# A change to a kernel

A Trainium2 kernel in raw Bass. Each change is traced through the code before it is run; then its result is given, and at the end why.

## The inputs

From the reference program:

~~~python
D_MODEL = 1024
BATCH = 1
SEQ = 512
DEPTH = 1
MLA_HEADS = 8
MLA_NOPE = 64
MLA_ROPE = 32
MLA_V = 64
MLA_QK = MLA_NOPE + MLA_ROPE
MLA_Q_RANK = 384
MLA_KV_RANK = 256
ROPE_THETA = 10000.0
NSA_HEADS = 8
NSA_KV_HEADS = 2
NSA_GROUP = NSA_HEADS // NSA_KV_HEADS
NSA_HEAD_DIM = 64
N_BRANCH = 3
CMP_BLOCK = 32
CMP_STRIDE = 16
CMP_HIDDEN = 128
SEL_BLOCK = 64
SEL_TOP_N = 16
WINDOW = 512
FORCE_SCORE = 1e4
REL_BUCKETS = 32
REL_MAX_DIST = 128
D_FF = 4 * D_MODEL
Q_BLOCK = 128
SEL_Q_BLOCK = 64
EPS = 1e-6
MLA_OUT = MLA_HEADS * MLA_V
NSA_OUT = NSA_HEADS * NSA_HEAD_DIM
MIX_WIDTH = MLA_OUT + NSA_OUT
IN_SPLIT_SIZES = (MLA_Q_RANK, MLA_KV_RANK, MLA_ROPE, NSA_HEADS * NSA_HEAD_DIM,
                  2 * N_BRANCH * NSA_KV_HEADS * NSA_HEAD_DIM, N_BRANCH * NSA_HEADS)
D_IN = sum(IN_SPLIT_SIZES)
kernel_name = "hymba_mla_nsa_hybrid_block"
_drawn_inputs = setup_inputs
def setup_inputs(seed: int = 0) -> dict:
    key = jax.random.key(seed)
    ks = jax.random.split(key, 21)
    L = DEPTH
    def nrm(k, shape, scale):
        return jax.random.normal(k, shape, jnp.float32) * scale
    def gain(k, shape):
        return 1.0 + 0.01 * jax.random.normal(k, shape, jnp.float32)
    return {
        "x": nrm(ks[0], (BATCH, SEQ, D_MODEL), 1.0),
        "ln1_g": gain(ks[1], (L, D_MODEL)),
        "w_in": nrm(ks[2], (L, D_MODEL, D_IN), D_MODEL ** -0.5),
        "mla_cq_norm_g": gain(ks[3], (L, MLA_Q_RANK)),
        "mla_ckv_norm_g": gain(ks[4], (L, MLA_KV_RANK)),
        "mla_w_uq": nrm(ks[5], (L, MLA_Q_RANK, MLA_HEADS * MLA_QK), MLA_Q_RANK ** -0.5),
        "mla_w_ukv": nrm(ks[6], (L, MLA_KV_RANK, MLA_HEADS * (MLA_NOPE + MLA_V)), MLA_KV_RANK ** -0.5),
        "mla_q_gain": gain(ks[7], (L, MLA_QK)),
        "mla_k_gain": gain(ks[8], (L, MLA_QK)),
        "nsa_q_gain": gain(ks[9], (L, NSA_HEAD_DIM)),
        "nsa_k_gain": gain(ks[10], (L, N_BRANCH, NSA_HEAD_DIM)),
        "nsa_cmp_pe": nrm(ks[11], (L, 2, CMP_BLOCK, NSA_HEAD_DIM), 0.1),
        "nsa_cmp_w1": nrm(ks[12], (L, 2, CMP_BLOCK * NSA_HEAD_DIM, CMP_HIDDEN), (CMP_BLOCK * NSA_HEAD_DIM) ** -0.5),
        "nsa_cmp_w2": nrm(ks[13], (L, 2, CMP_HIDDEN, NSA_HEAD_DIM), CMP_HIDDEN ** -0.5),
        "rel_bias": nrm(ks[14], (REL_BUCKETS, NSA_HEADS), 0.5),
        "grp_norm_mla": gain(ks[15], (L, MLA_OUT)),
        "grp_norm_nsa": gain(ks[16], (L, NSA_OUT)),
        "w_o": nrm(ks[17], (L, MIX_WIDTH, D_MODEL), MIX_WIDTH ** -0.5),
        "ln2_g": gain(ks[18], (L, D_MODEL)),
        "w_up": nrm(ks[19], (L, D_MODEL, D_FF), D_MODEL ** -0.5),
        "w_down": nrm(ks[20], (L, D_FF, D_MODEL), D_FF ** -0.5),
    }
def setup_inputs(seed=0):
    import zlib
    import numpy as np
    out = dict(_drawn_inputs(seed))
    spreads = {}
    factors = {'ln1_g': 4.749,
     'mla_cq_norm_g': 8.0,
     'mla_ckv_norm_g': 7.623,
     'mla_q_gain': 8.0,
     'mla_k_gain': 8.0,
     'nsa_q_gain': 8.0,
     'nsa_k_gain': 8.0,
     'grp_norm_mla': 8.0,
     'grp_norm_nsa': 8.0,
     'ln2_g': 7.643}
    for name, (base, spread) in spreads.items():
        noise = np.random.default_rng([zlib.crc32(name.encode()), seed]).standard_normal(out[name].shape)
        drawn = base * np.exp(spread * noise) if base else spread * noise
        out[name] = __import__('jax').numpy.asarray(drawn.astype(out[name].dtype))
    for name, factor in factors.items():
        out[name] = (out[name] * factor).astype(out[name].dtype)
    return out
~~~

## The kernel

This version passes the check below. Parts that the changes do not touch are left out, as marked.

~~~python
from contextlib import ExitStack
import concourse.bass as bass
import numpy as np
from concourse import mybir
F32 = mybir.dt.float32
F32R = mybir.dt.float32r
ALU = mybir.AluOpType
ACT = mybir.ActivationFunctionType
AX = mybir.AxisListType
P = 128
D_MODEL, SEQ, D_FF = 1024, 512, 4096
NT = SEQ // P
KD = D_MODEL // P
HEADS = 8
NOPE, ROPE, QK, VD = 64, 32, 96, 64
Q_RANK, KV_RANK = 384, 256
# ... lines 17 to 25 left out
IN_BLOCKS = {
# ... lines 27 to 30 left out
    "cmp": [(_KV, 256), (_KV + 768, 24)],
# ... lines 32 to 35 left out
def weight_pieces():
    out = []
    def add(what, count, width, split=True, first=0):
        out.extend((what, i, width, split) for i in range(first, count))
    add("cq", 4, 2 * BLOCK_COLS["cq"])
    add("ckv", 4, 2 * BLOCK_COLS["ckv"])
    add("uq", Q_RANK // P, HEADS * QK)
    add("nq", 2, 2 * BLOCK_COLS["nq"])
    add("ukv", KV_RANK // P, HEADS * (NOPE + VD))
    add("nq", 4, 2 * BLOCK_COLS["nq"], first=2)
    add("nkv", 4, 2 * BLOCK_COLS["nkv"])
    add("cmp", 4, 2 * BLOCK_COLS["cmp"])
    add("wo", 3, 1024)
    add("w1", 4, 1024, False)
    add("wo", 8, 1024, first=3)
    for half in range(2):
        add(("up", half), UP_HALF, 1024)
        for c in range(2):
            add(("down", half, c), UP_HALF // 2, 1024)
# ... lines 55 to 64 left out
class Signal:
# ... lines 66 to 68 left out
    def mark(self, key=0):
        self.count += self.step
        self.known[self.name, key] = self.count
        return self.sem, self.step
    def at(self, key=0):
        return self.sem, self.known.get((self.name, key), self.step)
UNITS = [("mla", t, h) for t in range(NT) for h in range(HEADS)]
N_MLA = len(UNITS)
for _b, _t in (("sel", 3), ("win", 3), ("sel", 2), ("win", 2), ("cmp", 3), ("sel", 1), ("cmp", 2), ("win", 1), ("cmp", 1),
               ("sel", 0), ("win", 0), ("cmp", 0)):
    UNITS += [(_b, _t, h) for h in range(1 if _b == "cmp" else HEADS)]
OUTS = list(dict.fromkeys(u[0:2] for u in UNITS))
# ... lines 81 to 83 left out
PARTS = [o for o in OUTS if o[0] in ("win", "cmp")]
# ... lines 85 to 94 left out
ROWS = [(b, t) for b in ("nkv", "cmp") for t in range(NT)]
# ... lines 96 to 105 left out
SQUARE_USERS = sorted([(n + 1, 0, key) for n, key in NORM_AT.items()] + [(n, 1, ("mix", 0, t)) for n, t in OT_HI.items()])
# ... lines 107 to 115 left out
DENSE += [("nkv", t) for t in range(NT)] + [("cmp", t) for t in range(NT)]
# ... lines 117 to 131 left out
SPLIT_AFTER, SPLIT_AT_UNIT = {}, {}
# ... lines 133 to 135 left out
for _m, _n in enumerate(SPLITS[RING:]):
# ... lines 137 to 140 left out
    if _what == "wo":
        SPLIT_AT_UNIT.setdefault(N_MLA + WO_SPLIT[PIECES[_n][1]], []).append(_n)
    elif _g == ("wo", 0, NT - 1, 1):
        SPLIT_AT_UNIT.setdefault(N_MLA + 58, []).append(_n)
    elif _g == ("nkv", NT - 1):
        SPLIT_AT_UNIT.setdefault(1 + unit_of(ROWS.index(_g), PIECES[SPLITS[_m]][1]), []).append(_n)
# ... lines 147 to 151 left out
def out_of(n):
    return OUTS.index(UNITS[n][0:2])
# ... lines 154 to 161 left out
def build(nc, a, out, known):
    with ExitStack() as ctx:
# ... lines 164 to 195 left out
        p_buf = place("p_buf", 2 * 512).rearrange("p (b n) -> p b n", b=2)
# ... lines 197 to 273 left out
        den, rden = stat(8 * 4), stat(8 * 4)
# ... lines 275 to 280 left out
        D, T, S, O = banks[0:2], banks[2:4], banks[4:6], banks[6:8]
# ... lines 282 to 295 left out
        squares, copied, turn_hi = signal("squares"), signal("copied"), signal("turn_hi")
        probs, relu_done, a_hi_done = signal("probs"), signal("relu_done"), signal("a_hi_done")
        ot_copied, ot_rest, normed = signal("ot_copied"), signal("ot_rest"), signal("normed")
        act_pt, exp_small = signal("act_pt"), signal("exp_small")
        summed, scaled, turn_lo = signal("summed"), signal("scaled"), signal("turn_lo")
        lows, dve_pt, o_used = signal("lows"), signal("dve_pt"), signal("o_used")
        mixed_last = signal("mixed_last")
        dve_step, x2_done, sq_done, a_lo_done = signal("dve_step"), signal("x2_done"), signal("sq_done"), signal("a_lo_done")
# ... lines 304 to 307 left out
        def bank_of(kind, key):
            return known.get(("bank", kind, key), 0)
# ... lines 310 to 314 left out
        def used_by(n):
            what, i, _, _ = PIECES[n]
            last = {"uq": Q_RANK // P, "ukv": KV_RANK // P, "wo": 2}.get(what, 4)
# ... lines 318 to 321 left out
            if i % last < last - 1:
# ... lines 323 to 326 left out
        def p_of(n):
            if n < N_MLA and n % 4 >= 2:
                return (p_near, p_mid, p_mid, p_far)[UNITS[n][1]][:, n % 4 - 2, :]
            return p_buf[:, n % 2, :]
        def p_last(n):
            return n - 4 if n < N_MLA + 2 else n - 2
        def pt_of(n):
            if n >= N_MLA:
                return pt_buf[:, n % 2, :]
            return pt_half[:, n % 4, :] if UNITS[n][1] < 2 else pt_far[:, n % 4, :]
# ... lines 337 to 350 left out
        def _(sp):
# ... lines 352 to 354 left out
            for n, (what, i, width, split) in enumerate(PIECES):
# ... lines 356 to 360 left out
                if n == X_AGAIN:
                    sp.wait_ge(*scaled.at(("nq", 0)))
                    sp.wait_ge(*mixed.at(N_MLA - 1))
                    sp.wait_ge(*scores.at(UNITS.index(("win", NT - 1, HEADS - 1))))
# ... lines 365 to 377 left out
        def _(pool):
# ... lines 379 to 382 left out
            def rsqrt(key, out_, in_, width, after=None):
                pool.tensor_scalar(in_, in_, 1.0 / width, EPS, ALU.mult, ALU.add).then_inc(*pool_step.mark(("ms", key)))
# ... lines 385 to 388 left out
            for t in range(NT):
                pool.wait_ge(*squares.at(("ln1", t)))
                rsqrt(("ln1", t), rs_ln[:, t:t + 1], ss_ln[:, t:t + 1], D_MODEL)
            pool.dma_start(onehot, a["onehot"]).then_inc(*onehot_in.mark("table"))
            pool.wait_ge(*consts_in.at())
            pool.tensor_scalar(const("g_q"), const("g_q"), -float(QK) ** -0.5, 1.0, ALU.mult, ALU.mult).then_inc(*pool_step.mark("gq"))
            pool.tensor_scalar(const("g_nq"), const("g_nq"), -float(HD) ** -0.5, 1.0, ALU.mult, ALU.mult).then_inc(*pool_step.mark("gnq"))
            pool.wait_ge(*pool_step.at("gq"))
            for name, tab in (("g_q", tab_q), ("g_k", tab_k)):
                g = const(name)
                for n, lo, hi in ((0, 0, NOPE), (NOPE, NOPE, QK), (QK, NOPE + 16, QK), (QK + 16, NOPE, NOPE + 16)):
                    w = hi - lo
                    gain = g[:, lo:hi].unsqueeze(1).to_broadcast([P, NT, w])
                    if n == 0:
                        ins = pool.tensor_scalar(tab[:, :, 0:w], gain, 1.0, 1.0, ALU.mult, ALU.mult)
                    else:
                        ins = pool.tensor_tensor(tab[:, :, n:n + w], gain, rope[:, :, n - NOPE:n - NOPE + w], ALU.mult)
                ins.then_inc(*pool_step.mark(name))
            for c, (b, width) in enumerate((("cq", Q_RANK), ("ckv", KV_RANK))):
                for t in range(NT):
                    pool.wait_ge(*squares.at((b, t)))
                    rsqrt((b, t), rs_c[:, c * NT + t:c * NT + t + 1], ss_c[:, c * NT + t:c * NT + t + 1], width)
            for t in range(NT):
                ins = pool.tensor_scalar(ss_kr[:, t:t + 1], ss_kr[:, t:t + 1], QK * EPS, 1.0, ALU.add, ALU.mult)
            ins.then_inc(*pool_step.mark("kr"))
            def head_rsqrt(name, t):
                b = t % 2
                ss, rs = ss_row[:, 8 * b:8 * b + 8], rs_row[:, 8 * b:8 * b + 8]
                pool.wait_ge(*summed.at((name, t)))
                pool.tensor_tensor(rs, ss, half_neg, ALU.pow).then_inc(*rsqrt_done.mark((name, t)))
            def rotate(name, t):
                tab = tab_q if name == "uq" else tab_k
                row = qk_row[:, t % 2, :].rearrange("p (h n) -> p h n", h=HEADS)
                fin = qk_out.rearrange("p (h n) -> p h n", h=HEADS)
                tmp = rope_t.rearrange("p (h n) -> p h n", h=HEADS)
                i = QK_ROWS.index((name, t))
                if i:
                    pool.wait_ge(*roped.at(QK_ROWS[i - 1]))
                pool.wait_ge(*scaled.at((name, t)))
                for lo, src in ((0, NOPE + 16), (16, NOPE)):
                    sin = tab[:, t, QK + lo:QK + lo + 16].unsqueeze(1).to_broadcast([P, HEADS, 16])
                    ins = pool.tensor_tensor(tmp[:, :, lo:lo + 16], row[:, :, src:src + 16], sin, ALU.mult)
                ins.then_inc(*pool_step.mark(("rot", name, t)))
                pool.wait_ge(*pool_step.at(("rot", name, t)))
                pool.wait_ge(*dve_step.at(("gain", name, t)))
                pool.tensor_tensor(fin[:, :, NOPE:QK], fin[:, :, NOPE:QK], tmp, ALU.add).then_inc(*roped.mark((name, t)))
            pool.wait_ge(*dve_step.at("vec3"))
            pool.dma_start(vec_dram, bias_vec).then_inc(*vec_out.mark())
            head_rsqrt(*QK_ROWS[0])
            for i, key in enumerate(QK_ROWS[:-2]):
                head_rsqrt(*QK_ROWS[i + 1])
                rotate(*key)
            head_rsqrt(*QK_ROWS[-1])
            pool.wait_ge(*vec_out.at())
            pool.wait_ge(*dense_done.at(("ukv", NT - 1, 1)))
            pool.dma_start(bias, bass.AP(vec_dram.tensor, 0, [[1, P], [VEC, HEADS], [1, SEQ]])).then_inc(*bias_in.mark())
            def norm_rsqrt(key):
                j = NORMS.index(key) % 2
                n = 8 if key[0] == "nq" else 4
                pool.wait_ge(*summed.at(key))
                rsqrt(key, rs_row[:, 8 * j:8 * j + n], ss_row[:, 8 * j:8 * j + n], HD)
            def weigh(n):
                kind, t, h = UNITS[n]
                p = p_of(n)[:, 0:(t + 1) * P]
                d = h + 8 * (out_of(n) % 4)
                pool.wait_ge(*dve_step.at(("rden", n)))
                pool.tensor_scalar(p, p, rden[:, d:d + 1], 1.0, ALU.mult, ALU.mult).then_inc(*normed.mark(n))
# ... lines 456 to 466 stand in the diff
                    ot_rsqrt(OT_RS[n])
            pool.wait_ge(*scores.at(N_MLA - 1))
            pool.memset(v_diag, 0.0)
            pool.memset(hid_v, 0.0)
            pool.memset(hid_k, 0.0)
            pool.memset(k_cmp, 0.0).then_inc(*pool_step.mark("zeros"))
            for h in range(HEADS):
                pool.dma_start(bias_ct[32 * (h % 4):32 * (h % 4) + 32, h // 4, :],
                               bass.AP(vec_dram.tensor, h * VEC + NEAR, [[CMP_STRIDE, NC], [1, SEQ]])
                               ).then_inc(*biasc_in.mark(h))
            def mix_row_of(g, t):
                pool.wait_ge(*squares.at(("mix", g, t)))
                at = g * NT + t
                rsqrt(("mix", g, t), rs_mix[:, at:at + 1], ss_mix[:, at:at + 1], 512)
                i = MIXES.index((g, t))
                if (g, t) == (1, 0):
                    return
                if i >= 2:
                    pool.wait_ge(*turned.at(("mix", *MIXES[i - 2])))
                pool.wait_ge(*rsqrt_done.at(("mix", g, t)))
                if i == 0:
                    pool.wait_ge(*dense_done.at(("wo", 0, 0, 1)))
                pool.tensor_scalar(mix_row[:, i % 2, :], o_nsa[:, t % 2, :], rs_mix[:, at:at + 1], 1.0, ALU.mult, ALU.mult).then_inc(*mix_done.mark((g, t)))
            def sum_branches(kind, t):
                if kind == "cmp":
                    pool.wait_ge(*o_summed.at(("win", t)))
                pool.wait_ge(*dve_step.at(("o", kind, t)))
                pool.tensor_tensor(o_nsa[:, t % 2, :], o_nsa[:, t % 2, :], raw_row[:, PARTS.index((kind, t)) % 2, :], ALU.add).then_inc(*o_summed.mark((kind, t)))
            pool.wait_ge(*pair_lo.at(("k", NT - 1)))
            pool.dma_start(gain_ln2, a["gain_ln2"]).then_inc(*gain2_in.mark())
            for n, t in OT_RS.items():
                if n > N_MLA:
                    ot_rsqrt(t)
            pool.wait_ge(*dve_step.at("kc_ss"))
            rsqrt("kc", kc_rs[0:64, :], kc_ss[0:64, :], HD)
            for t in (3, 2):
                sum_branches("win", t)
            for t in (3, 2):
                sum_branches("cmp", t)
                mix_row_of(1, t)
            for kind in ("win", "cmp"):
                sum_branches(kind, 1)
            def ln2_rsqrt(t):
                pool.wait_ge(*squares.at(("ln2", t)))
                rsqrt(("ln2", t), rs_ln[:, t:t + 1], ss_ln[:, t:t + 1], D_MODEL)
            mix_row_of(1, 1)
            ln2_rsqrt(3)
            ln2_rsqrt(2)
            mix_row_of(1, 0)
            ln2_rsqrt(1)
            ln2_rsqrt(0)
        @block.scalar
        def _(act):
            act.dma_start(ident, a["consts"][:, 0:P]).then_inc(*ident_in.mark())
            def split_hi(n):
                m, width = SPLIT_AT[n], PIECES[n][2]
                act.wait_ge(*raw_in[n % RAW].at(n))
                if m >= RING:
                    act.wait_ge(*used_by(SPLITS[m - RING]))
                if PIECES[n][0] == "wo":
                    act.wait_ge(*consts_in.at())
                    for j, gain in enumerate(group_gains(n)):
                        ins = act.activation(w_hi[:, m % RING, 512 * j:512 * j + 512], raw[:, n % RAW, 512 * j:512 * j + 512], ACT.Copy, scale=gain)
# ... lines 530 to 532 left out
            def after(group):
                for n in SPLIT_AFTER.get(group, ()):
                    split_hi(n)
            def to_hi(key, dst, cols, width):
                act.wait_ge(*turned.at(key))
                src = TD[bank_of("T", key)][:, 0:cols * width].rearrange("p (k s) -> p k s", k=cols)
                if key[0] == "mix":
                    src = backwards(src)
                act.activation(dst, src, ACT.Copy).then_inc(*turn_hi.mark(key))
            def ln1_square(t):
                act.wait_ge(*x_in[t].at())
                if t:
                    act.wait_ge(*squares.at(("ln1", t - 1)))
                act.activation(ln_sq, x[:, t, :], ACT.Square, accum_out=ss_ln[:, t:t + 1]).then_inc(*squares.mark(("ln1", t)))
# ... lines 547 to 557 left out
            def cq_out(t):
                key = ("cq", t)
                act.wait_ge(*dense_done.at(key))
                if t:
                    act.wait_ge(*squares.at(("cq", t - 1)))
                act.activation(square[:, 0:Q_RANK], latent_bank(t)[:, 0:Q_RANK], ACT.Square, accum_out=ss_c[:, t:t + 1]).then_inc(*squares.mark(key))
                act.activation(c_row[:, t, 0:Q_RANK], latent_bank(t)[:, 0:Q_RANK], ACT.Copy).then_inc(*copied.mark(key))
            def ckv_out(t):
# ... lines 566 to 568 left out
                act.wait_ge(*squares.at(("ckv", t - 1) if t else ("cq", NT - 1)))
                act.activation(square[:, KV_RANK:KV_RANK + ROPE], bank[:, KV_RANK:KV_RANK + ROPE], ACT.Square, accum_out=ss_kr[:, t:t + 1]).then_inc(*squares.mark(("kr", t)))
                act.activation(square[:, 0:KV_RANK], bank[:, 0:KV_RANK], ACT.Square, accum_out=ss_c[:, NT + t:NT + t + 1]).then_inc(*squares.mark(key))
# ... lines 572 to 605 left out
            for i, (name, t) in enumerate(QK_ROWS):
# ... lines 607 to 615 left out
                for c in range(2):
# ... lines 617 to 619 left out
                    act.activation(sq[:, 4 * c:4 * c + 4, :], src[c][:, :, 0:n], ACT.Square).then_inc(*squares.mark((name, t, c)))
# ... lines 621 to 627 left out
                for m in ROW_SPLITS.get(i, ()):
# ... lines 629 to 637 left out
            def exp_unit(n):
                kind, t, h = UNITS[n]
                nk = 2 * P if kind == "cmp" else (t + 1) * P
# ... lines 641 to 647 left out
                if kind == "cmp":
                    act.activation(p_of(n)[:, 0:nk], s_buf[:, n % 2, 0:nk], ACT.Exp, scale=-1.0).then_inc(*probs.mark(n))
                else:
                    m, d = (h + 8 * out_of(n)) % 16, h + 8 * (out_of(n) % 4)
                    act.activation(p_of(n)[:, 0:nk], s_buf[:, n % 2, 0:nk], ACT.Exp, scale=-1.0,
                                   bias=neg_max[:, m:m + 1], accum_out=den[:, d:d + 1]).then_inc(*probs.mark(n))
            def pt_out(n):
                kind, t, h = UNITS[n]
                nk = 2 * P if kind == "cmp" else (t + 1) * P
# ... lines 657 to 660 left out
            def compress_in(t):
                act.wait_ge(*dense_done.at(("cmp", t)))
                bank = D[bank_of("D", ("cmp", t))]
                act.wait_ge(*scaled.at(("nkv", NT - 2 + t // 2)))
                act.activation(raw_cmp[:, t, :], bank[:, 0:256], ACT.Copy).then_inc(*copied.mark(("raw", t)))
                act.activation(gates[:, t, :], bank[:, 256:280], ACT.Exp, scale=-1.0).then_inc(*copied.mark(("cmp", t)))
            def norm_in(key):
# ... lines 668 to 671 left out
                if b == "nq":
                    act.activation(square.rearrange("p (r n) -> p r n", r=4), n_q[:, :, t * P:(t + 1) * P], ACT.Square).then_inc(*squares.mark(key))
# ... lines 674 to 679 left out
                act.activation(two_b(square), src[:, :, 0, :], ACT.Square).then_inc(*squares.mark(key))
                act.activation(n_v[:, t, :, :], src[:, :, 1, :], ACT.Copy).then_inc(*copied.mark(("nv", t)))
                act.activation(two_b(raw_row[:, t % 2, :]), src[:, :, 0, :], ACT.Copy).then_inc(*copied.mark(key))
            def ot_out(t):
# ... lines 684 to 687 left out
                if square_before(("mix", 0, t)):
                    act.wait_ge(*summed.at(square_before(("mix", 0, t))))
                act.activation(square, O[t % 2], ACT.Square).then_inc(*squares.mark(("mix", 0, t)))
            def pair_his(n):
                if n in PAIR_KEYS:
                    t = PAIR_KEYS[n]
                    cols = slice(t * P, (t + 1) * P)
                    act.wait_ge(*dense_done.at(("cmp", t)))
# ... lines 696 to 700 left out
                if n in PAIR_QUERIES:
                    t = PAIR_QUERIES[n]
                    dst = q_pairs[t]
                    if n >= N_MLA:
                        act.wait_ge(*(scores.at(UNITS.index(("win", 2, HEADS - 1))) if t == 0 else mixed.at(N_MLA - 1)))
# ... lines 706 to 711 left out
            def mla_step(n):
# ... lines 713 to 719 left out
                for m in UNIT_SPLITS.get(n, ()):
# ... lines 721 to 727 left out
            def mix_square(g, t):
                i = MIXES.index((g, t))
                if i:
                    act.wait_ge(*squares.at(("mix", *MIXES[i - 1])))
                else:
                    act.wait_ge(*summed.at(SQUARE_USERS[-1]))
                act.activation(square, o_nsa[:, t % 2, :], ACT.Square, accum_out=ss_mix[:, g * NT + t:g * NT + t + 1]).then_inc(*squares.mark(("mix", g, t)))
            def ln_square(t):
                act.wait_ge(*x2_done.at((1, t, 1)))
                if t < NT - 1:
                    act.wait_ge(*squares.at(("ln2", t + 1)))
                act.activation(ln2_sq, x[:, t, :], ACT.Square, accum_out=ss_ln[:, t:t + 1]).then_inc(*squares.mark(("ln2", t)))
# ... lines 740 to 742 left out
            last = len(UNITS)
            for n in range(last + 6):
                if n - 4 >= 0 and n - 4 < N_MLA and (n - 4) % 2 == 0:
                    pt_out(n - 4)
                if n - 3 >= N_MLA and n - 3 < last and (n - 3) % 2 == 0:
                    pt_out(n - 3)
                if n - 1 >= 0 and n - 1 < last:
# ... lines 750 to 763 left out
                if done >= N_MLA and (done < last) and UNITS[done][0] == "cmp" and UNITS[done][1] > 0:
                    t = UNITS[done][1]
                    act.wait_ge(*o_summed.at(("cmp", t)))
                    mix_square(1, t)
                done = n - 10
                if done >= N_MLA and UNITS[done][0] == "cmp" and UNITS[done][1]:
                    t = UNITS[done][1]
                    to_hi(("mix", 1, t), act_hi[:, 4:8, t * P:(t + 1) * P], 4, P)
                for m in SPLIT_AT_UNIT.get(n, ()):
# ... lines 773 to 778 left out
            act.wait_ge(*o_used.at(("cmp", 0)))
            mix_square(1, 0)
            ln_square(1)
            to_hi(("mix", 1, 0), act_hi[:, 4:8, 0:P], 4, P)
# ... lines 783 to 801 left out
        def _(dve):
# ... lines 803 to 814 left out
            def after(group):
                for n in SPLIT_AFTER.get(group, ()):
                    split_lo(n)
            def to_lo(key, dst, hi, cols):
                dve.wait_ge(*turn_hi.at(key))
                src = TD[bank_of("T", key)][:, 0:cols * P].rearrange("p (k s) -> p k s", k=cols)
                if key[0] == "mix":
# ... lines 822 to 884 left out
            def head_sums(name, t):
                n = QK if name == "uq" else NOPE
                dve.wait_ge(*squares.at((name, t, 1)))
                ss = ss_row[:, 8 * (t % 2):8 * (t % 2) + 8]
                dve.tensor_reduce(ss, qk_sq[:, 0:HEADS * n].rearrange("p (h n) -> p h n", h=HEADS),
                                  AX.X, ALU.add).then_inc(*dve_step.mark(("ss", name, t)))
# ... lines 891 to 893 left out
                if name == "uq":
                    dve.tensor_scalar(ss, ss, 1.0 / QK, EPS, ALU.mult, ALU.add).then_inc(*summed.mark((name, t)))
                else:
                    dve.tensor_scalar(ss, ss, ss_kr[:, t:t + 1], 1.0 / QK, ALU.add, ALU.mult).then_inc(*summed.mark((name, t)))
# ... lines 898 to 919 left out
            for i, key in enumerate(QK_ROWS):
# ... lines 921 to 925 left out
                for m in ROW_SPLITS.get(i + 1, ())[0:2]:
# ... lines 927 to 929 left out
                for m in ROW_SPLITS.get(i + 1, ())[2:]:
                    split_lo(SPLITS[m])
            def low_unit(n):
                kind, t, h = UNITS[n]
# ... lines 934 to 936 left out
                if n >= 2:
                    dve.wait_ge(*probs.at(n - 2))
                if kind == "cmp":
                    s = s_buf[:, b, 0:256]
                    s3 = s.rearrange("p (h c) -> p h c", h=HEADS)
                    nm = neg_max[:, (8 * out_of(n)) % 16:(8 * out_of(n)) % 16 + 8]
                    dve.tensor_tensor(s.rearrange("p (g n) -> p g n", g=2), bank[:, 0:256].rearrange("p (g n) -> p g n", g=2),
                                      bias_c[:, t, :, :], ALU.add).then_inc(*dve_step.mark(("c0", t)))
                    dve.wait_ge(*dve_step.at(("c0", t)))
                    dve.tensor_reduce(nm, s3, AX.X, ALU.min).then_inc(*dve_step.mark(("c1", t)))
# ... lines 947 to 951 left out
                m = (h + 8 * out_of(n)) % 16
                other = const("mask")[:, SEQ - nk:] if kind == "mla" else bias[:, h, SEQ - nk:]
                dve.tensor_tensor_reduce(s_buf[:, b, 0:nk], bank[:, 0:nk], other, 1.0, LEAST, ALU.add, ALU.min,
                                         neg_max[:, m:m + 1]).then_inc(*lows.mark(n))
            def pt_out(n):
                kind, t, h = UNITS[n]
                nk = 2 * P if kind == "cmp" else (t + 1) * P
# ... lines 959 to 962 left out
            def out_row(kind, t):
                m = OUTS.index((kind, t))
                bank = O[m % 2].rearrange("p (h n) -> p h n", h=HEADS)
                d, r = den[:, 8 * (m % 4):8 * (m % 4) + 8], rden[:, 8 * (m % 4):8 * (m % 4) + 8]
                n = max(i for i, u in enumerate(UNITS) if u[0] == kind and u[1] == t)
                dve.wait_ge(*probs.at(n))
                if kind == "cmp":
                    dve.wait_ge(*dve_step.at(("den", t)))
# ... lines 971 to 974 left out
                j = ("cmp", "sel", "win").index(kind)
# ... lines 976 to 983 left out
                else:
# ... lines 985 to 991 left out
                    if t == 0:
                        dve.wait_ge(*dve_step.at(("o", kind, t)))
                        dve.wait_ge(*o_used.at(("sel" if kind == "win" else "win", t)))
                        dve.tensor_tensor(o_nsa[:, t % 2, :], o_nsa[:, t % 2, :], tmp, ALU.add).then_inc(*o_used.mark((kind, t)))
            def nsa_sum(key):
                j = NORMS.index(key) % 2
                n = 8 if key[0] == "nq" else 4
                dve.wait_ge(*squares.at(key))
                dve.tensor_reduce(ss_row[:, 8 * j:8 * j + n], square[:, 0:n * HD].rearrange("p (h n) -> p h n", h=n),
                                  AX.X, ALU.add).then_inc(*summed.mark(key))
# ... lines 1002 to 1018 left out
                    dve.wait_ge(*turned.at(NORMS[i - 2]))
                else:
                    dve.wait_ge(*roped.at(QK_ROWS[-1]))
                if b == "nq" and t == NT - 1:
                    dve.wait_ge(*turned.at((*QK_ROWS[-1], 1)))
                fin = o_nsa[:, j, :]
                if b == "nq":
                    gain = const("g_nq").unsqueeze(1).unsqueeze(1).to_broadcast([P, 2, 4, HD])
                    dve.tensor_tensor(fin.rearrange("p (r g n) -> p g r n", r=4, g=2), row.rearrange("p (g r) n -> p g r n", g=2),
                                      gain, ALU.mult).then_inc(*scaled.mark(key))
                else:
                    gain = const("g_nk")[:, HD:3 * HD].rearrange("p (b n) -> p b n", b=2).unsqueeze(2).to_broadcast([P, 2, 2, HD])
                    dve.tensor_tensor(fin[:, 0:256].rearrange("p (b g n) -> p b g n", b=2, g=2), row.rearrange("p (b g) n -> p b g n", b=2),
                                      gain, ALU.mult).then_inc(*scaled.mark(key))
            def nsa_turned(key):
                b, t = key
                k = 4 if b == "nq" else 2
                dve.wait_ge(*turned.at(key))
                dst = (n_q if b == "nq" else n_k)[:, :, t * P:(t + 1) * P]
                src = TD[bank_of("T", key)][:, 0:k * P].rearrange("p (k s) -> p k s", k=k)
                dve.tensor_copy(dst, backwards(src) if b == "nq" else src).then_inc(*dve_step.mark(("turned", key)))
            def gate_row(t):
                dve.wait_ge(*copied.at(("cmp", t)))
                g = gates[:, t, :]
                dve.tensor_scalar(g, g, 1.0, None, ALU.add).then_inc(*dve_step.mark(("g0", t)))
                dve.wait_ge(*dve_step.at(("g0", t)))
                dve.reciprocal(g, g).then_inc(*dve_step.mark(("g1", t)))
            def pair_los(n):
                if n - 1 in PAIR_KEYS:
                    t = PAIR_KEYS[n - 1]
                    cols = slice(t * P, (t + 1) * P)
                    dve.wait_ge(*pair_hi.at(("k", t)))
                    for g in range(2):
                        ps = slice(64 * g, 64 * g + 64)
                        for half in range(2):
                            ins = dve.tensor_tensor(act_lo[64 * half:64 * half + 64, 4 + g:8:2, cols], n_k[ps, :, cols],
                                                    act_hi[ps, 4 + g:8:2, cols].bitcast(F32), ALU.subtract)
                    ins.then_inc(*pair_lo.mark(("k", t)))
                if n - 1 in PAIR_QUERIES:
                    t = PAIR_QUERIES[n - 1]
                    dst = q_pairs[t]
                    cols = slice(t * P, (t + 1) * P)
                    dve.wait_ge(*pair_hi.at(("q", t)))
                    dve.tensor_tensor(dst[64:128, 0:4, :], n_q[0:64, :, cols], dst[0:64, 0:4, :].bitcast(F32), ALU.subtract)
                    dve.tensor_tensor(dst[64:128, 4:8, :], n_q[64:128, :, cols], dst[64:128, 4:8, :].bitcast(F32),
                                      ALU.subtract).then_inc(*pair_lo.mark(("q", t)))
            dve.wait_ge(*pool_step.at("gnq"))
            def mla_step(n):
                if n in HEADS_AT:
                    head_rows(*HEADS_AT[n])
                if n - 5 in NORM_AT:
                    nsa_turned(NORM_AT[n - 5])
                if n - 3 in NORM_AT:
                    nsa_row(NORM_AT[n - 3])
                if n - 1 in NORM_AT:
                    nsa_sum(NORM_AT[n - 1])
                if n - 1 in ROW_END[NT:]:
                    gate_row(ROW_END.index(n - 1) - NT)
                for m in UNIT_SPLITS.get(n, ()):
                    split_lo(SPLITS[m])
            def unit_den(n):
                d = UNITS[n][2] + 8 * (out_of(n) % 4)
                dve.wait_ge(*probs.at(n))
                dve.reciprocal(rden[:, d:d + 1], den[:, d:d + 1]).then_inc(*dve_step.mark(("rden", n)))
            def ot_low(t):
                bank = O[t % 2].rearrange("p (c s) -> p c s", c=4)
                dve.wait_ge(*ot_copied.at(t))
                dve.tensor_tensor(ot_lo[t], backwards(bank), ot_hi[t].bitcast(F32), ALU.subtract).then_inc(*ot_rest.mark(t))
                dve.wait_ge(*squares.at(("mix", 0, t)))
                if t:
                    dve.wait_ge(*turned.at(("ss", t - 1)))
                by_token = square.rearrange("p (c s) -> p s c", c=4)[:, ::-1, :]
                dve.tensor_reduce(ot_sum, by_token, AX.X, ALU.add).then_inc(*summed.mark(("mix", 0, t)))
            def ot_mean(t):
                dve.wait_ge(*turned.at(("ss", t)))
                dve.tensor_scalar(ss_mix[:, t:t + 1], O[t % 2][:, 0:1], 1.0 / 512, EPS, ALU.mult, ALU.add).then_inc(*dve_step.mark(("ms", t)))
            def low_taps(t):
                bank = TD[bank_of("T", ("taps", t))][:, 0:2 * P].rearrange("p (j s) -> p j s", j=2)
                lo = int(t == 0)
                for i in range(2):
                    dve.wait_ge(*copied.at(("taps", t, i)))
                    dve.tensor_copy(tap_planes[HD:P, 2 * i:2 * i + 2, t * P - 1 + lo:(t + 1) * P - 1],
                                    bank[HD * i:HD * i + HD, :, lo:]).then_inc(*dve_step.mark(("taps", t, i)))
            def mix_lows(g, t):
                at = (slice(None), slice(4 * g, 4 * g + 4), slice(t * P, (t + 1) * P))
                to_lo(("mix", g, t), act_lo[at], act_hi[at], 4)
            def compress(u):
                if u == KC_AT:
                    dve.wait_ge(*turned.at("kc"))
                    dve.tensor_copy(kc_row, S[1][0:64, TAIL:TAIL + HD]).then_inc(*dve_step.mark("kc0"))
                    dve.wait_ge(*dve_step.at("kc0"))
                    dve.tensor_tensor(kc_sq, kc_row, kc_row, ALU.mult).then_inc(*dve_step.mark("kc1"))
                    dve.wait_ge(*dve_step.at("kc1"))
                    dve.tensor_reduce(kc_ss[0:64, :], kc_sq, AX.X, ALU.add).then_inc(*dve_step.mark("kc_ss"))
                if u == VC_AT:
                    dve.wait_ge(*turned.at("vc"))
                    for h in range(4):
                        ps = slice(32 * h, 32 * h + 32)
                        dve.tensor_copy(v_diag[ps, :, HD * h:HD * h + HD],
                                        S[1][0:NC, TAIL:TAIL + 2 * HD].rearrange("p (g n) -> p g n", g=2)).then_inc(*dve_step.mark(("vd", h)))
                if u == KT_AT - 1:
                    dve.wait_ge(*rsqrt_done.at("kc"))
                    dve.scalar_tensor_tensor(kc_sq, kc_row, kc_rs[0:64, :], const("g_nk", 64)[:, 0:HD], ALU.mult, ALU.mult).then_inc(*dve_step.mark("kc2"))
                if u == KT_AT:
                    dve.wait_ge(*turned.at("kcT"))
                    dve.tensor_copy(k_cmp[0:64, 0:NC], S[1][0:64, TAIL:TAIL + NC]).then_inc(*dve_step.mark("k0"))
                    dve.tensor_copy(k_cmp[64:128, NC:2 * NC], S[1][0:64, TAIL + NC:TAIL + 2 * NC]).then_inc(*dve_step.mark("k_cmp"))
                if u in (1, 3, 5, 7):
                    low_taps(u // 2)
                if u == 4:
                    dve.wait_ge(*turned.at("gt"))
                    dve.tensor_copy(gate_t.rearrange("p (t s) -> p t s", t=NT),
                                    backwards(TD[bank_of("T", "gt")][0:24, :].rearrange("p (t s) -> p t s", t=NT))).then_inc(*dve_step.mark("gt"))
                if u == 6:
                    dve.wait_ge(*turned.at("gates"))
                    dve.tensor_copy(gates, TD[bank_of("T", "gates")][:, 0:NT * 24].rearrange("p (t n) -> p t n", t=NT)).then_inc(*dve_step.mark("gates"))
                if u in (8, 9):
                    g = u - 8
                    dve.wait_ge(*turned.at(("bc", g)))
                    dve.tensor_copy(bias_c[:, :, g, :], TD[bank_of("T", ("bc", g))].rearrange("p (t n) -> p t n", t=NT)).then_inc(*dve_step.mark(("bc", g)))
                if u == 9:
                    dve.wait_ge(*turned.at(("bc", 1)))
                    dve.tensor_copy(tap_planes[:, 4:6, 0:CMP_BLOCK:2], const("pe").rearrange("p (kv l) -> p kv l", kv=2)).then_inc(*dve_step.mark("pe_rows"))
                if u in (14, 18):
                    kv = (u - 14) // 4
                    dve.wait_ge(*turned.at(("hid", kv)))
                    bank = TD[bank_of("T", ("hid", kv))]
                    dve.tensor_copy(pe_col[:, kv:kv + 1], bank[:, 2 * N_CMP:2 * N_CMP + 1]).then_inc(*dve_step.mark(("pe", kv)))
                    dve.wait_ge(*dve_step.at(("pe", kv)))
                    dve.tensor_scalar(z_buf[:, 0, kv, :], bank[:, 0:2 * N_CMP], pe_col[:, kv:kv + 1], None, ALU.add).then_inc(*dve_step.mark(("z", kv)))
                if u in (16, 21):
                    kv = (u - 16) // 5
                    dve.wait_ge(*exp_small.at(kv))
                    e = z_buf[:, 1, kv, :]
                    dve.tensor_scalar(e, e, 1.0, None, ALU.add).then_inc(*dve_step.mark(("e1", kv)))
                    dve.wait_ge(*dve_step.at(("e1", kv)))
                    dve.reciprocal(z_buf[:, 2, kv, :], e).then_inc(*dve_step.mark(("e2", kv)))
                    dve.wait_ge(*dve_step.at(("e2", kv)))
                    z = z_buf[:, 0, kv, :].rearrange("p (g c) -> p g c", g=2)
                    r = z_buf[:, 2, kv, :].rearrange("p (g c) -> p g c", g=2)
                    if kv == 0:
                        dve.wait_ge(*pool_step.at("zeros"))
                        dve.tensor_tensor(hid_k.rearrange("p (g c) -> p g c", g=2)[:, :, 0:N_CMP], z, r, ALU.mult).then_inc(*dve_step.mark("hid_k"))
                    else:
                        dve.tensor_tensor(hid_v[:, :, 0:N_CMP], z, r, ALU.mult).then_inc(*dve_step.mark("hid_v"))
            def residual(g, t, c):
                dve.wait_ge(*dense_done.at(("wo", g, t, c)))
                xs = x[:, t, 512 * c:512 * c + 512]
                if g == 0:
                    dve.wait_ge(*x_back.at(NT - 1))
                    dve.wait_ge(*rsqrt_done.at(("mix", 0, t)))
                    dve.scalar_tensor_tensor(xs, D[bank_of("D", ("wo", g, t, c))], rs_mix[:, t:t + 1], xs,
                                             ALU.mult, ALU.add).then_inc(*x2_done.mark((g, t, c)))
                    return
                dve.wait_ge(*x2_done.at((0, t, c)))
                dve.tensor_tensor(xs, D[bank_of("D", ("wo", g, t, c))], xs, ALU.add).then_inc(*x2_done.mark((g, t, c)))
            last = len(UNITS)
            for n in range(last + 9):
                if n - 4 >= 0 and n - 4 < N_MLA and (n - 4) % 2 == 1:
                    pt_out(n - 4)
                if n - 3 >= N_MLA and n - 3 < last and (n - 3) % 2 == 1:
# ... lines 1180 to 1208 stand in the diff
                        residual(g, t, c)
                done = n - 11
                if done >= N_MLA and done < last and UNITS[done][0] == "cmp":
                    mix_lows(1, UNITS[done][1])
                for t in (3, 2):
                    if n - N_MLA == LN2_AT[t][1]:
                        dve.wait_ge(*gain2_in.at())
                        ln2_rows(t)
                    if n - N_MLA == LN2_AT[t][2]:
                        ln_lows(t, "ln2")
            dve.wait_ge(*rsqrt_done.at(("mix", 1, 0)))
            dve.wait_ge(*turned.at(("mix", 1, 2)))
            dve.tensor_scalar(mix_row[:, 1, :], o_nsa[:, 0, :], rs_mix[:, NT:NT + 1], None, ALU.mult).then_inc(*mixed_last.mark())
            ln2_rows(1)
            mix_lows(1, 0)
            ln_lows(1, "ln2")
            residual(1, 0, 0)
            after(("wo", 1, 0, 0))
            residual(1, 0, 1)
            ln2_rows(0)
            after(("wo", 1, 0, 1))
            ln_lows(0, "ln2")
            for half in range(2):
                for f in range(UP_HALF):
                    dve.wait_ge(*relu_done.at((half, f)))
                    if f >= 2 or half:
                        dve.wait_ge(*a_lo_done.at((half, f - 2) if f >= 2 else (0, UP_HALF - 2 + f)))
                    dve.tensor_tensor(sq_b[:, f % 2, :], relu_b[:, f % 2, :], relu_b[:, f % 2, :], ALU.mult).then_inc(*sq_done.mark((half, f)))
                    after(("up", half, f))
                    dve.wait_ge(*a_hi_done.at((half, f)))
                    dve.tensor_tensor(a_lo[:, f, :], sq_b[:, f % 2, :], a_hi[:, f, :].bitcast(F32), ALU.subtract).then_inc(*a_lo_done.mark((half, f)))
                for c in range(2):
                    for i in range(UP_HALF // 2):
                        after(("down", half, c, i))
                    for t in range(NT):
                        dve.wait_ge(*mixed.at(("down", half, c, t)))
                        xs = x[:, t, 512 * c:512 * c + 512]
                        if half:
                            dve.wait_ge(*x2_done.at(("part", c, t)))
                        done = y_done.mark((t, c)) if half else x2_done.mark(("part", c, t))
                        dve.tensor_tensor(xs, down_banks(half, c)[t], xs, ALU.add).then_inc(*done)
        @block.tensor
        def _(pe):
            bank_users = {"D": [], "T": []}
            def take(kind, key, freed_by):
                users = bank_users[kind]
                if len(users) >= 2:
                    sig, k = users[-2]
                    pe.wait_ge(*sig.at(k))
                known["bank", kind, key] = len(users) % 2
                users.append((sig_key := freed_by))
                return (D if kind == "D" else T)[(len(users) - 1) % 2]
            def three(dst, act_cols, n, w_cols, start, stop):
                a_h, a_l = act_cols
                w_h, w_l = w_cols
                pe.matmul(dst, a_h, w_h, start=start, stop=False)
                pe.matmul(dst, a_h, w_l, start=False, stop=False)
                return pe.matmul(dst, a_l, w_h, start=False, stop=stop)
            def piece(what, i):
                n = PIECE_AT[what, i]
                pe.wait_ge(*lo_done.at(n))
                m = SPLIT_AT[n] % RING
                return w_hi[:, m, :], w_lo[:, m, :]
            def used(ins, what, i):
# ... lines 1273 to 1414 left out
            def score_unit(n):
                kind, t, h = UNITS[n]
                nk = (t + 1) * P
                bank = S[n % 2]
                if n >= 2:
                    pe.wait_ge(*(dve_step.at(("c0", UNITS[n - 2][1])) if UNITS[n - 2][0] == "cmp" else lows.at(n - 2)))
# ... lines 1421 to 1429 left out
                elif kind == "cmp":
# ... lines 1431 to 1441 left out
            def turn_unit(n):
                kind, t, h = UNITS[n]
                pe.wait_ge(*(normed if kind == "mla" else probs).at(n))
                count = 2 if kind == "cmp" else t + 1
                turn(("p", n), [p_of(n)[:, j * P:(j + 1) * P] for j in range(count)], (act_pt if n % 2 == 0 else dve_pt, n))
            def mix_unit(n):
                kind, t, h = UNITS[n]
                m = out_of(n)
                bank = O[m % 2]
                pe.wait_ge(*(act_pt if n % 2 == 0 else dve_pt).at(n))
                if h == 0 or kind == "cmp":
                    k2, t2 = OUTS[m - 2]
                    pe.wait_ge(*(dve_step.at(("ms", t2)) if k2 == "mla" else o_used.at((k2, t2)) if k2 == "sel" else dve_step.at(("o", k2, t2))))
                if kind == "cmp":
# ... lines 1456 to 1462 left out
            def mix_pair(n):
                _, t, h = UNITS[n]
# ... lines 1465 to 1473 left out
            def ot_squares(t):
                pe.wait_ge(*summed.at(("mix", 0, t)))
# ... lines 1476 to 1498 left out
            def turn_mix(g, t):
                pe.wait_ge(*(mixed_last.at() if (g, t) == (1, 0) else mix_done.at((g, t))))
                turn(("mix", g, t), [mix_row[:, MIXES.index((g, t)) % 2, k * P:(k + 1) * P] for k in range(4)],
                     (turn_lo, ("mix", g, t)), kind="D")
            def compress(u):
                if u == 0:
                    pe.wait_ge(*copied.at(("cmp", NT - 1)))
# ... lines 1506 to 1521 left out
            def project_out(g, t, c, j):
                key = ("wo", g, t, c)
                if j == 0:
                    take("D", key, (x2_done, (g, t, c)))
                    pe.wait_ge(*(turn_lo.at(("mix", g, t)) if g else ot_rest.at(t)))
# ... lines 1527 to 1548 left out
            last = len(UNITS)
            for n in range(last + 10):
                if n == N_MLA:
                    pe.wait_ge(*dve_step.at(("turned", NORMS[-1])))
                if n < last:
                    if UNITS[n] == ("cmp", NT - 1, 0):
# ... lines 1555 to 1566 left out
                if n - 4 >= N_MLA and n - 4 < last:
# ... lines 1568 to 1570 left out
                if n - 2 >= N_MLA and n - 2 < last:
# ... lines 1572 to 1576 left out
                if n - 9 >= N_MLA and n - 9 < last and UNITS[n - 9][0] == "cmp":
                    turn_mix(1, UNITS[n - 9][1])
                for job in WO_AT.get(n - N_MLA, ()):
# ... lines 1580 to 1583 left out
                if n == last + 6:
# ... lines 1585 to 1692 left out
~~~

## The check

Each version is built for the chip and then run in the instruction-level simulator with its race detector on. The run must end, and the outputs must be finite and agree with the reference within bounds. A version can fail by a data race, a semaphore race, a deadlock, NaN or inf, wrong values, a read of memory that it has not written, or a refusal by the build. The simulator fills memory that was never written with NaN and refuses most reads of bytes that still belong to an earlier tile.

## Change 1, to the kernel above

~~~diff
--- before.py
+++ after.py
@@ -456,11 +456,11 @@
             def ot_rsqrt(t):
                 pool.wait_ge(*dve_step.at(("ms", t)))
                 pool.tensor_tensor(rs_mix[:, t:t + 1], ss_mix[:, t:t + 1], half_neg[:, 0:1], ALU.pow).then_inc(*rsqrt_done.mark(("mix", 0, t)))
-            for n in range(N_MLA + 1):
+            for n in range(N_MLA + 2):
                 if n - 1 in HEADS_AT:
                     rotate(*HEADS_AT[n - 1])
-                if n >= 1:
-                    weigh(n - 1)
+                if n >= 2:
+                    weigh(n - 2)
                 if n - 2 in NORM_AT:
                     norm_rsqrt(NORM_AT[n - 2])
                 if n in OT_RS:
@@ -1180,29 +1180,29 @@
                     pt_out(n - 3)
                 if n == N_MLA:
                     dve.wait_ge(*bias_in.at())
+                if n - 2 >= N_MLA and n - 2 < last and UNITS[n - 2][0] == "cmp":
+                    t, m = UNITS[n - 2][1], out_of(n - 2)
+                    dve.wait_ge(*probs.at(n - 2))
+                    dve.tensor_reduce(den[:, 8 * (m % 4):8 * (m % 4) + 8], p_buf[:, (n - 2) % 2, 0:256].rearrange("p (h c) -> p h c", h=HEADS),
+                                      AX.X, ALU.add).then_inc(*dve_step.mark(("den", t)))
                 if n < last:
                     low_unit(n)
                 compress(n - N_MLA)
                 pair_los(n)
                 if n < N_MLA:
                     mla_step(n)
-                if n >= 1 and n - 1 < N_MLA:
-                    unit_den(n - 1)
+                if n >= 2 and n - 2 < N_MLA:
+                    unit_den(n - 2)
                 if n in OT_LO:
                     ot_low(OT_LO[n])
                 if n in OT_MS:
                     ot_mean(OT_MS[n])
-                if n - 1 >= N_MLA and n - 1 < last and UNITS[n - 1][0] == "cmp":
-                    t, m = UNITS[n - 1][1], out_of(n - 1)
-                    dve.wait_ge(*probs.at(n - 1))
-                    dve.tensor_reduce(den[:, 8 * (m % 4):8 * (m % 4) + 8], p_buf[:, (n - 1) % 2, 0:256].rearrange("p (h c) -> p h c", h=HEADS),
-                                      AX.X, ALU.add).then_inc(*dve_step.mark(("den", t)))
                 done = n - 5
                 if done >= N_MLA and done < last:
                     kind, t, h = UNITS[done]
                     if kind == "cmp" or h == HEADS - 1:
                         out_row(kind, t)
-                for m in SPLIT_AT_UNIT.get(n, ()):
+                for m in SPLIT_AT_UNIT.get(n - 1, ()):
                     split_lo(m)
                 for g, t, c, j in WO_AT.get(n - N_MLA, ()):
                     if j:
~~~

### Trace

1. The diff, hunk by hunk.
 - Pool loop: `range(N_MLA + 1)` becomes `range(N_MLA + 2)`, and `weigh(n - 1)` becomes `weigh(n - 2)`. Touches `p_of`, `rden`, `normed`.
 - DVE: the cmp `den` reduction moves from the end of iteration u+1 to iteration u+2, ahead of `low_unit(u+2)`. Touches `den`, `p_buf`, `dve_step`.
 - DVE: `unit_den(n - 1)` becomes `unit_den(n - 2)`. Touches `den`, `rden`, `probs`.
 - DVE: `SPLIT_AT_UNIT.get(n)` becomes `.get(n - 1)` for `split_lo`. Touches the low halves of the weight ring and `lo_done`.

2. Trip counts. N_MLA = 4·8 = 32. NSA units are eight sel/win rows of 8 plus four cmp, 68, so last = 100. Pool n = 2 weighs 0, n = 17 weighs 15, n = 33 weighs 31; the loop ends at 33. DVE does `unit_den(0)` at 2, 15 at 17 and 31 at 33. Every weigh has its own `("rden", n)` mark, and all 32 units are covered.

3. Does Pool trip 33 do extra work? `HEADS_AT[32]` would be needed for another rotate, but DVE calls `head_rows` for the keys of `HEADS_AT` only under `n < N_MLA`. `NORM_AT[31]` would be needed for another norm, but `nsa_turned(NORM_AT[n - 5])` runs only for n < 32, so a norm that finishes has key at most 26. `if n in OT_RS` could repeat `ot_rsqrt` if 33 were a key, because the later loop takes `n > N_MLA`. The table is left out. For t = 3 the last unit is 31 and DVE's `pt_out(31)` runs at 35, so its mean cannot precede that and its key cannot usefully be 33. For t = 2 the last unit is 23, whose DVE `pt_out` is at 27. A key of 33 is not shown; this stays an unseen detail.

4. Pool against DVE for deadlock. Pool trip n needs `rden(n-2)`, from DVE iteration n; before, it needed `rden(n-1)`, also from DVE iteration n. DVE `nsa_row` for key k at k+3 needs Pool's `norm_rsqrt` of trip k+2, which sits behind `weigh(k)`, which needs DVE iteration k+2. That is strictly earlier than k+3. Trip 11: Pool needs DVE 11, and DVE 12 needs Pool 11. No cycle.

5. Consumers of `normed`. `turn_unit(n)` waits `normed.at(n)`. DVE `pt_out(n - 4)` leads iteration n, so unit 29 is copied at 33 and unit 31 at 35. `rden(29)` is issued in DVE 31 and `rden(31)` in DVE 33, both two iterations ahead of that copy. ACT's `pt_out(30)` at 34 needs `rden(30)`, from DVE 32. The exact PE trip of the MLA turn is in lines left out. If it is n-3, PE 33 turns 30 and needs DVE 32, whose `low_unit(32)` needs `scores(32)` already issued. The order therefore closes for that spacing, and the pt copies at n-4 (against n-3 for NSA units, whose printed guard is n-2) are consistent with it.

6. The boundary. `unit_den(31)` now follows `compress(1)` and `pair_los(33)`. Could either wait for unit 31's own result? `pair_his` for n ≥ 32 can wait `mixed.at(N_MLA - 1)`. That needs DVE `pt_out(31)` at iteration 35, so a `pair_los(33)` depending on it would already stop DVE before 35 in the passing order, with no help from `unit_den`. Such a key cannot be 32. `compress(1)` runs `low_taps(0)`, waiting `copied(("taps", 0, i))`. A wait there on unit 31's mix would likewise block the passing version. A dependence on `turn_unit(31)` alone is not ruled out by printed lines, but PE's `compress(0)` begins at PE 32, before a turn of 31 at 34. No printed cycle.

7. Slot reuse under the delayed weigh. MLA units 0, 1 modulo 4 use `p_buf`, the other MLA units the named buffers, and the NSA units `p_buf`; `p_last(n)` is n-4 until 33, then n-2. Unit 32 reuses `p_buf[0]` of unit 28; `rden(28)` is in DVE 30 and `weigh(28)` in Pool 30. Unit 33 reuses 29, and 34 reuses 32, which has no weigh. Nothing in the chain asks for a weigh later than its producer.

8. `den` and `rden` columns: d = h + 8·(out % 4). MLA rows take blocks 0..3. Unit 31 sits in block 3; block 3 is next used by out 7 (win, t = 2), far after DVE 33. Block 0 is rewritten from unit 32 on, while the `unit_den` of t = 0 ended at DVE 9. No early overwrite.

9. The moved reduction. The question is whether exp of unit u+2 can overwrite `p_buf[u % 2]` while the reduction reads it. The cmp t = 3 unit is 32 + 32 = 64: the reduction reads `p_buf[0]` in DVE 66, and exp 66 writes `p_buf[0]`. That exp reads `s_buf` and `neg_max`, which `low_unit(66)` produces and marks by `lows`. The reduction is placed before `if n < last: low_unit(n)`. The Trainium skill's TensorE page gives ACT and DVE strict FIFO queues, so the reading instruction precedes the one whose mark lets exp start. Placing it at its old spot, after `low_unit(u+2)`, would have lost that; the move to the front keeps it. Its wait `probs.at(n - 2)` is the same wait `low_unit` makes, so it adds no new blocking.

10. Reader of the sums: `out_row` at done = n-5 waits `("den", t)`. For unit 64 the reduction is in DVE 66 and `out_row` in 69. Last cmp unit 99: reduction at 101, `out_row` at 104, within `range(last + 9)` = 0..108. Operands are unchanged: SBUF fp32 in, eight columns out.

11. Implied orderings lost with the old wait. Old iteration n ended knowing `probs(n-1)`; new knows `probs(n-2)`. At the next trip `low_unit(n+1)` waits `probs(n-1)` explicitly, so `mla_step` loses nothing. Later items in the same trip have their own waits: `ot_copied`, `squares`, `probs` in `out_row`, `dense_done` in `residual`. Closed.

12. Late low splits. ACT still issues `split_hi` for key n at trip n of `range(106)`; DVE reaches key 105 at 106, inside 0..108. None are dropped, and key -1 does not exist. Does a consumer stand too near? PE's `piece` waits `lo_done`. A WO job at key+1 with its residual in DVE key+1 is still served, since the split loop precedes the residual loop. A job in the very trip of the key would block: DVE key+1 needs `scores(key+1)`, behind that job. `WO_SPLIT` and `WO_AT` are left out, so the distance cannot be read. Splits lead their use by design, and nothing printed places a job in the key's own trip.

13. Semaphore values. `dve_step` and `lo_done` are counted signals, and their `at` values come from `known`, keyed by name. Reordered marks on one in-order engine change counts, not meanings.

14. Weighing. The riskiest new access is the read of `p_buf` by the late reduction, closed by its place before `low_unit(n)`. What remains is a deadlock if the unseen WO tables have no slack, and a repeated `ot_rsqrt` if 33 is a key. Neither follows from printed lines, and the shift is consistent across Pool and DVE. The forecast is a pass.

Verdict before the run: it passes the check (chance of passing: 75 in 100).

### Result

The version failed with a data race.

~~~text
PsumBankConflict: PSUM bank conflict (core 0): DVE READ(bank6) and the earlier Activation READ(bank6) both use PSUM bank 6, partitions 0-31, and nothing orders them: the earlier instruction is Activation instruction #157 and engine DVE is only synchronized with Activation instructions through #156.
Prior Instruction I-1020 : ACT Activation wait:S[summed]>=12 out=[dt.float32@square_72_set:[[512, 128], [1, 512]]] in=[dt.float32@bank6_set:[[512, 128], [1, 512]], 0, 1, 0] func=ActivationFunctionType.Square  update:S[squares]++1
Current Instruction I-2307 : DVE TensorTensor wait:S[ot_copied]>=1 out=[dt.float32r@ot_lo0_84_set:[[512, 128], [1, 512]]] in=[dt.float32@bank6_set+127:[[512, 128], [128, 4], [-1, 128]], dt.float32@ot_hi0_80_set:[[512, 128], [1, 512]]] op=AluOpType.subtract  update:S[ot_rest]++1
~~~

## Trying a fix

The message names two reads of PSUM bank 6. The earlier is Activation #157, the `Square` into `square` that `ot_out` makes from `O[t % 2]`, with `summed`>=12 as its own wait. The DVE subtract of `ot_low` waits only `ot_copied`>=1, which covers Activation through #156, likely the copy before the square. `ot_low` waits `squares` for that square only after its bank read. The old `unit_den(n - 1)`, just ahead of `ot_low`, waited `probs.at(n - 1)`, likely marked after the square, and so hid this. `unit_den(n - 2)` set it off: `low_unit` had already waited for that mark. The repair must order the bank read and the square, here the read after the square. Moving the existing `squares` wait up does this for every t and keeps the later weighing. Printed `ot_mean` already follows it.

~~~diff
--- before.py
+++ after.py
@@ -1084,6 +1084,6 @@
                 bank = O[t % 2].rearrange("p (c s) -> p c s", c=4)
                 dve.wait_ge(*ot_copied.at(t))
+                dve.wait_ge(*squares.at(("mix", 0, t)))
                 dve.tensor_tensor(ot_lo[t], backwards(bank), ot_hi[t].bitcast(F32), ALU.subtract).then_inc(*ot_rest.mark(t))
-                dve.wait_ge(*squares.at(("mix", 0, t)))
                 if t:
                     dve.wait_ge(*turned.at(("ss", t - 1)))
~~~

The DVE subtract now starts after both Activation reads of the bank, and the reduction of `square` keeps its order behind the same wait. Only `ot_rest` is marked later, and the printed waits of the square are not on it, so no cycle appears. No count or space changes. The remaining risk is another ordering that `probs.at(n - 1)` supplied to left-out code, or the shifted `split_lo`; the printed lines show neither, so a pass is likelier. Chance of passing: 81 in 100.

The patched version passed the check.

The pass confirms that the bank read, ordered behind the Square's own increment, closes the race. The patch cures the fault and keeps every hunk of the change. That the copy is #156 and that the old `probs` mark followed the Square rest on left-out lines, as the cause's "likely" says. The shifted `split_lo` had no run of its own, and the patched version was not run on a chip.

## Why change 1 failed

The rule that decides: two engines may not use one PSUM bank on the same partitions unordered, even when both only read. It is the check's own rule, and the Trainium skill's PSUM page gives the same one. Before the change, the exp wait of `unit_den(n - 1)` protected the subtract of `ot_low` (likely: the `ot_out` call and `OT_LO` are left out).

A chip could be harmed: that page measured ScalarE-read with VectorE-read on one bank and quadrant raising `PSUM_COLLISION` with mostly wrong data, if the two overlap (not run here).

The trace in hindsight. Step 11 went wrong. It asked what the old wait had ordered, then closed with "Later items in the same trip have their own waits: `ot_copied`, `squares`". It assumed those waits covered every access of `ot_low`, though `squares` guarded only the later reduction over `square`. `ot_out` prints an ACT Square of `O[t % 2]`, and `ot_low` stands just after the shifted `unit_den`, so the gap was visible. Step 14 carried the error on: it named only a deadlock and a repeated `ot_rsqrt` as what remained, and left this race out.

Step 9's conclusion held: the reduction stands before `low_unit(n)` on one in-order queue, and the pass of the patched version shows no race there in the simulator.

The deadlock left open in steps 12 and 14 did not occur in the patched version, which has the same split shift. Whether the `ot_rsqrt` repeat of step 3 happens is not shown, since `OT_RS` is left out; if it does, it caused no failure there.

To carry over. When a wait on another engine is moved to an earlier count, take each later instruction on that queue and check that something still orders it against the other engine's accesses, in one direction or the other: for each PSUM bank that both touch on shared partitions, reads included, and for any other bytes that both touch where at least one writes. A wait inside the same helper but after the access orders nothing for it.
